# A change to a kernel

A Trainium2 kernel in raw Bass. Each change is traced through the code before it is run; then its result is given, and at the end why.

## The inputs

From the reference program:

~~~python
D_MODEL = 1024
BATCH = 1
SEQ = 256
DEPTH = 1
N_BRANCH = 4
BRANCH_W = D_MODEL // 4
POOL_WINDOWS = (2, 4, 8, 16)
POOL_GROUPS = len(POOL_WINDOWS)
POOL_GW = BRANCH_W // POOL_GROUPS
SG_HEADS = 4
SG_CHUNK = 128
SG_HD = BRANCH_W // SG_HEADS
CONV_WIDTH = 31
ATT_HEADS = 4
ATT_HD = BRANCH_W // ATT_HEADS
ATT_BLOCK = 128
COL_SIZES = (
    BRANCH_W,
    2 * BRANCH_W,
    2 * BRANCH_W,
    BRANCH_W,
    BRANCH_W,
    BRANCH_W,
    ATT_HEADS,
    N_BRANCH * D_MODEL,
)
COL_TOTAL = int(sum(COL_SIZES))
COL_SPLITS = tuple(int(i) for i in np.cumsum(COL_SIZES)[:-1])
N_EXPERTS = 64
TOP_K = 6
N_GROUPS = 8
TOPK_GROUPS = 4
EXPERT_FF = 256
SHARED_FF = 256
ROUTE_SCALE = 2.5
MOE_CHUNK = 128
EPS = 1e-6
N_MOD = 6
kernel_name = "hybrid_pool_sgmlp_conformer_fox_moe_adaln"
_drawn_inputs = setup_inputs
def setup_inputs(seed: int = 0) -> dict:
    key = jax.random.key(seed)
    ks = jax.random.split(key, 32)
    f32 = jnp.float32
    n = lambda i, shape: jax.random.normal(ks[i], shape, dtype=f32)
    L, D, E = DEPTH, D_MODEL, N_EXPERTS
    return {
        "x": n(0, (BATCH, SEQ, D)),
        "c": n(1, (BATCH, D)),
        "w_in": n(2, (L, D, COL_TOTAL)) * D ** -0.5,
        "b_f": 3.0 + 0.5 * n(3, (L, ATT_HEADS)),
        "pool_w": n(4, (L, POOL_GROUPS, POOL_GW, POOL_GW)) * POOL_GW ** -0.5,
        "pool_scale": 1.0 + 0.1 * n(5, (L, BRANCH_W)),
        "sg_ln_g": 1.0 + 0.1 * n(6, (L, BRANCH_W)),
        "sg_ln_b": 0.02 * n(7, (L, BRANCH_W)),
        "sg_w": n(8, (L, SG_HEADS, SG_CHUNK, SG_CHUNK)) * (0.5 * SG_CHUNK ** -0.5),
        "sg_b": 1.0 + 0.1 * n(9, (L, SG_HEADS, SG_CHUNK)),
        "conv_w": n(10, (L, CONV_WIDTH, BRANCH_W)) * CONV_WIDTH ** -0.5,
        "conv_b": 0.02 * n(11, (L, BRANCH_W)),
        "conv_ln_g": 1.0 + 0.1 * n(12, (L, BRANCH_W)),
        "conv_ln_b": 0.02 * n(13, (L, BRANCH_W)),
        "w_branch": n(14, (L, N_BRANCH, BRANCH_W, D)) * BRANCH_W ** -0.5,
        "w_out": n(15, (L, D, D)) * D ** -0.5,
        "mix_norm_g": 1.0 + 0.1 * n(16, (L, D)),
        "ffn_norm_g": 1.0 + 0.1 * n(17, (L, D)),
        "ada_w": n(18, (L, D, N_MOD * D)) * (0.5 * D ** -0.5),
        "ada_b": 0.02 * n(19, (L, N_MOD * D)),
        "router_w": n(20, (L, D, E)) * D ** -0.5,
        "router_bias": 0.01 * n(21, (L, E)),
        "exp_w1": n(22, (L, E, D, EXPERT_FF)) * D ** -0.5,
        "exp_w3": n(23, (L, E, D, EXPERT_FF)) * D ** -0.5,
        "exp_w2": n(24, (L, E, EXPERT_FF, D)) * EXPERT_FF ** -0.5,
        "shared_w1": n(25, (L, D, SHARED_FF)) * D ** -0.5,
        "shared_w3": n(26, (L, D, SHARED_FF)) * D ** -0.5,
        "shared_w2": n(27, (L, SHARED_FF, D)) * SHARED_FF ** -0.5,
        "final_norm_g": 1.0 + 0.1 * n(28, (D,)),
    }
def setup_inputs(seed=0):
    import zlib
    import numpy as np
    out = dict(_drawn_inputs(seed))
    spreads = {}
    factors = {'sg_ln_g': 3.095, 'sg_ln_b': 26.535, 'conv_b': 3.527, 'conv_ln_b': 3.761}
    for name, (base, spread) in spreads.items():
        noise = np.random.default_rng([zlib.crc32(name.encode()), seed]).standard_normal(out[name].shape)
        drawn = base * np.exp(spread * noise) if base else spread * noise
        out[name] = __import__('jax').numpy.asarray(drawn.astype(out[name].dtype))
    for name, factor in factors.items():
        out[name] = (out[name] * factor).astype(out[name].dtype)
    return out
~~~

## The kernel

This version passes the check below. Parts that the changes do not touch are left out, as marked.

~~~python
from contextlib import ExitStack
import concourse.bass as bass
from concourse import mybir
F32 = mybir.dt.float32
I32 = mybir.dt.int32
F32R = mybir.dt.float32r
ALU = mybir.AluOpType
ACT = mybir.ActivationFunctionType
AX = mybir.AxisListType.X
P = 128
D = 1024
T = 256
TB = T // P
KD = D // P
BW = 256
NB = 4
HEADS = 4
HD = BW // HEADS
TAPS = 31
E = 64
TOPK = 6
GROUPS = 8
TOPG = 4
ROUTE_SCALE = 2.5
FF = 256
CAP = 64
PAIRS = E // 2
MAX_PASS = T // CAP
EPS = 1e-6
NEG = -1e30
COL = {"pool": 0, "sg_u": 256, "sg_v": 512, "conv_a": 768, "conv_g": 1024, "q": 1280, "k": 1536,
       "v": 1792, "f": 2048, "gate": 2052}
# ... lines 33 to 42 stand in the diff
LAG = 3
AHEAD = 2
N_GATE = 16
N_EARLY = 8
ADA_AT = [0, 2, 1, 3, 4, 5, 8, 9, 6, 7, 10, 11]
CONV_FIRST = 15
def unit_plan():
    units = [("ada", i) for i in range(8)] + [("mix", i) for i in range(8)]
    for g in range(N_GATE):
        if g % 4 == 3:
            units.append(("branch", g // 4))
        units += [("gate", g), ("ada", 8 + g)]
    units += [("out", i) for i in range(4)] + [("sw1", 0), ("sw3", 0)]
    return units
UNITS = unit_plan()
SHIFT = -len(UNITS) % SLOTS
SLOT = {u: (i + SHIFT) % SLOTS for i, u in enumerate(UNITS)}
LAST = {SLOT[u]: u for u in UNITS}
BEFORE = {u: UNITS[i - SLOTS] for i, u in enumerate(UNITS) if i >= SLOTS}
FILLS = {u: i // SLOTS for i, u in enumerate(UNITS)}
CONST = {"ident": 128, "upper": 128, "strict": 128, "ones": 256,
         "fold": 64, "inv": 512, "iota": 64, "thr": 3, "mask": 384}
C_AT, C_W = {}, 0
# ... lines 66 to 71 left out
P_AT, P_W = {}, 0
# ... lines 73 to 81 left out
def decoder_layer(nc, a, out):
    with ExitStack() as ctx:
        def sb(name, shape, dt=F32):
            return ctx.enter_context(nc.sbuf_tensor(name, shape, dt))
        def sem(name):
            return ctx.enter_context(nc.semaphore(name))
        def carver(region, size):
            at = [0]
            def carve(*shape, parts=P):
                n = 1
                for d in shape:
                    n *= d
                flat = region[0:parts, at[0]:at[0] + n]
                at[0] += n
                assert at[0] <= size, (at[0], size)
                if len(shape) == 1:
                    return flat
                names = "abcd"[:len(shape)]
                pattern = "p (" + " ".join(names) + ") -> p " + " ".join(names)
                return flat.rearrange(pattern, **{x: d for x, d in zip(names, shape)})
            return carve
        ring = sb("ring", [P, SLOTS, UNIT])
        const_misc = sb("const_misc", [P, C_W + M_W])
        const, misc = const_misc[:, 0:C_W], const_misc[:, C_W:C_W + M_W]
# ... lines 106 to 112 stand in the diff
        csig = sb("csig", [P, KD])
        cact = sb("cact", [P, KD])
        part2 = sb("part2", [P, 2, 512])
        ada_c = sb("ada_c", [P, 4, 4])
        a_c = sb("a_c", [P, KD])
        s_c = sb("s_c", [P, KD])
        ssq = sb("ssq", [P, 8])
        rstd = sb("rstd", [P, 16])
        nmax = sb("nmax", [P, HEADS, 2])
        psum_p = sb("psum_p", [P, HEADS, 2])
        rden = sb("rden", [P, HEADS, 2])
        stats = sb("stats", [P, TB, 6])
        mv = sb("mv", [P, TB, 2])
        need = sb("need", [P, TB])
        wsum = sb("wsum", [P, TB])
        most = sb("most", [P, 1])
        over = sb("over", [P, 3])
        n_pass = sb("n_pass", [P, 1], I32)
        top8 = sb("top8", [P, TB, 8])
        def mi(name, pattern, **kw):
            return misc[:, M_AT[name]:M_AT[name] + MISC[name]].rearrange(pattern, **kw)
        wf = mi("wf", "p (k h) -> p k h", h=HEADS)
        sgw = mi("sg_w", "p (h t) -> p h t", h=HEADS)
        sg_g = misc[:, M_AT["sg_g"]:M_AT["sg_g"] + BW]
        sg_beta = misc[:, M_AT["sg_beta"]:M_AT["sg_beta"] + BW]
        sg_bias = mi("sg_bias", "p (j t) -> p j t", j=2)
        pool_w = mi("pool_w", "p (j d) -> p j d", j=2)
# ... lines 140 to 146 stand in the diff
        h2 = reg2[:, :].rearrange("p (b d) -> p b d", b=TB)
        reg3 = sb("reg3", [P, 2 * D])
        c3 = carver(reg3, 2 * D)
        zv, tv, zu, tu = c3(TB, BW), c3(TB, BW), c3(2, T), c3(2, T)
        gate_m, scale_f = reg3[:, 0:D], reg3[:, D:2 * D]
        final_g = scale_f
        reg4 = sb("reg4", [P, 2 * D])
        prob = reg4[:, 0:HEADS * 384].rearrange("p (h t) -> p h t", h=HEADS)
        gate_f, shift_f = reg4[:, 0:D], reg4[:, D:2 * D]
        with ExitStack() as mixing:
            def early(name, shape):
                return mixing.enter_context(nc.sbuf_tensor(name, shape, F32))
            reg1 = early("reg1", [P, 2 * D])
            xn = reg1[:, :].rearrange("p (b d) -> p b d", b=TB)
            qa = reg1[0:KA, 0:D].rearrange("p (h t) -> p h t", h=HEADS)
            ka = reg1[0:KA, D:2 * D].rearrange("p (h t) -> p h t", h=HEADS)
            merged = reg1[:, :].rearrange("p (k t) -> p k t", k=KD)
            W5 = 5 * (PP + T)
            reg5 = early("reg5", [P, W5])
            junk = reg5[:, 0:D]
            c5 = carver(reg5, W5)
            w2s, w4s, w8s = c5(2, PP + T), c5(2, PP + T), c5(PP + T)
            W6 = 8284
            reg6 = early("reg6", [P, W6])
            c6 = carver(reg6, W6)
            y = c6(NB, 2, T)
            gb = c6(2 * T)
            glu = c6(2, PAD + T)
            conv = c6(2, T)
            sq_c = c6(2, T)
            sig_c = c6(2, T)
            mean_c, rs_c = sig_c[:, 0, :], sig_c[:, 1, :]
            zp = c6(2, PP + T)
            pooled = c6(2, T)
            sig = c6(LAG + 2, 2 * T)
# ... lines 182 to 197 stand in the diff
        cr = carver(flat2, 2 * 512)
        score, sel, gt, eq = cr(TB, E), cr(TB, E), cr(TB, E), cr(TB, E)
        pre, picked, pos, gates = cr(TB, E), cr(TB, E), cr(TB, E), cr(TB, E)
        cm = carver(gate_m, D)
        top = cm(TB, GROUPS, 8)
        gs, gt_g, eq_g, pre_g = (cm(TB, GROUPS) for _ in range(4))
        hidT_s = cm(TB, 2, P)
        ch = carver(shift_f, D)
        sg1, th, hid = ch(FF), ch(FF), ch(FF)
        bank = [ctx.enter_context(nc.psum_tensor(f"bank{i}", [P, 512], F32)) for i in range(8)]
        B_UNIT = [0, 1]
        B_CAST = [3, 3, 3, 3, 3, 3, 3, 2]
        B_OUT = [0, 1, 2, 3]
        B_GATH, B_HID, B_Y = 4, 5, [6, 7]
        B_FIRST = [7, 3]
        B_SCORE = [0, 1]
        landed = [sem(f"landed{s}") for s in range(SLOTS)]
        w13_landed = [sem(f"w13_landed{r}") for r in range(RING_PAIRS)]
        w2_landed = [sem(f"w2_landed{r}") for r in range(RING_PAIRS)]
        w13_used = [sem(f"w13_used{r}") for r in range(RING_PAIRS)]
        w2_used = [sem(f"w2_used{r}") for r in range(RING_PAIRS)]
        names = """x_in const_in par_in misc_in late_in bias_in v_step a_step p_step
# ... lines 220 to 227 left out
            part_done rest_done sc_half sc_read sc_mm score_done clear_done picked_done rank_done npass_done sh_done sh_sig sh_hid sh_T sh_TT sw2_in
            take_built pair_gates gate_mm slot_gated gathered gath_read sig1_done th_done hid_done turn_done turn_read
            give_read y0_done y_top y_split pos_next sum_done x3_done x3_sq x3_var x3_rstd fin_done stored""".split()
        S = {n: sem(n) for n in names}
        unit_read = [sem(f"unit_read{b}") for b in range(2)]
        def cn(name, lo=0, hi=None):
            at = C_AT[name]
            return const[:, at + lo:at + (CONST[name] if hi is None else hi)]
        def pr(name, lo=0, hi=None):
            at = P_AT[name]
            return par[:, at + lo:at + (PARAM[name] if hi is None else hi)]
# ... lines 239 to 248 left out
        def source(u):
# ... lines 250 to 253 left out
            if kind in ("mix", "gate"):
                c = COL[MIX[i]] if kind == "mix" else COL["gate"] + (i % 4) * D + (i // 4) * 256
# ... lines 256 to 270 left out
        def _(sp):
            sp.dma_start(x_sb[:, :, :], a["x"][0].rearrange("(b p) d -> p b d", p=P)).then_inc(S["x_in"], 16)
            for u in UNITS:
                if u in BEFORE:
                    sp.wait_ge(*used_up(BEFORE[u]))
# ... lines 276 to 279 left out
                sp.dma_start(dst, src).then_inc(landed[SLOT[u]], 16)
            def load_13(r, e, w, it):
                sp.dma_start(ring[:, 6 * r + 2 * e + w, :],
                             w13_src[w][bass.ds(it * (2 * RING_PAIRS) + (2 * r + e), 1)].rearrange("e p n -> (e p) n"))\
                  .then_inc(w13_landed[r], 16)
            def load_2(r, e, it):
                sp.dma_start(ring[:, 6 * r + 4 + e, :],
                             w2_src[bass.ds(it * (2 * RING_PAIRS) + (2 * r + e), 1)].rearrange("e p n -> (e p) n"))\
                  .then_inc(w2_landed[r], 16)
            def load_step(use, it):
                for r in range(RING_PAIRS):
                    sp.wait_ge(w13_used[r], use)
# ... lines 292 to 294 left out
                    sp.wait_ge(w2_used[r], use)
                    for e in range(2):
                        load_2(r, e, it)
            for r in range(RING_PAIRS):
                for e in range(2):
                    for w in range(2):
                        sp.wait_ge(*used_up(LAST[6 * r + 2 * e + w]))
                        load_13(r, e, w, 0)
                for e in range(2):
                    sp.wait_ge(*used_up(LAST[6 * r + 4 + e]))
                    load_2(r, e, 0)
            with sp.Fori(1, STEPS - 1) as it:
                load_step(it, it)
            sp.wait_ge(S["npass_done"], 1)
            passes = sp.value_load(n_pass[0:1, 0:1], min_val=1, max_val=MAX_PASS)
            with sp.Fori(STEPS - 1, passes * STEPS) as use:
                load_step(use, use % STEPS)
            for k in range(4):
                sp.wait_ge(S["fin_done"], k + 1)
                tb, hf = k // 2, k % 2
                sp.dma_start(out[0, tb * P:(tb + 1) * P, hf * 512:(hf + 1) * 512],
                             h2[:, tb, hf * 512:(hf + 1) * 512]).then_inc(S["stored"], 16)
            sp.wait_ge(S["stored"], 64)
        @block.gpsimd
        def _(pool):
# ... lines 320 to 328 left out
            pool.dma_start(router[:, :, :], a["router_w"][0].rearrange("(p k) e -> p k e", k=KD)).then_inc(S["late_in"], 16)
            pool.dma_start(r_bias[:, :], a["router_bias"][0:1, :].partition_broadcast(P)).then_inc(S["late_in"], 16)
            fill(w2s[:, :, 0:PP], 0.0, 2)
            fill(w4s[:, :, 0:PP], 0.0, 3)
            fill(w8s[:, 0:PP], 0.0, 4)
            pool.wait_ge(S["xT_done"], 2 * KD)
            fill(qa[HD:KA, :, :], 1.0, 5)
            fill(ka[HD:KA, :, :], 1.0, 6)
            pool.wait_ge(S["sg_y"], 1)
            pool.wait_ge(S["pool_mm"], 1)
            pool.dma_start(shared_w2, a["shared_w2"][0].rearrange("(p j) d -> p (j d)", j=2)).then_inc(S["sw2_in"], 16)
            pool.wait_ge(S["pT_done"], HEADS)
            pool.wait_ge(S["av_done"], 1)
            for dst, v in ((gate_m, 2), (scale_b, 4), (shift_f, 3), (gate_f, 5)):
                pool.dma_start(dst, a["ada_bp"][0:1, v * D:(v + 1) * D].partition_broadcast(P)).then_inc(S["bias_in"], 16)
            pool.dma_start(scale_f, a["ffn_norm_g"][0:1, :].partition_broadcast(P)).then_inc(S["bias_in"], 16)
            pool.wait_ge(S["h2_done"], TB)
# ... lines 346 to 356 stand in the diff
            act.dma_start(par[:, :], a["par"]).then_inc(S["par_in"], 16)
            act.dma_start(const[:, 0:C_EARLY], a["const"][:, 0:C_EARLY]).then_inc(S["const_in"], 16)
            act.wait_ge(S["par_in"], 16)
            act.activation(csig[:, :], pr("c"), ACT.Sigmoid).then_inc(S["c_sig"], 1)
            act.wait_ge(S["x_in"], 16)
            for tb in range(TB):
                link(act.activation(junk[:, :], x_sb[:, tb, :], ACT.Square, accum_out=ssq[:, tb:tb + 1]))
            act.activation(ssq[:, 2:4], ssq[:, 0:2], ACT.Copy, scale=1.0 / D).then_inc(S["x_sq"], 1)
            act.wait_ge(S["x_var"], 1)
            act.activation(rstd[:, 2:4], rstd[:, 0:2], ACT.Sqrt).then_inc(S["x_rstd"], 1)
            for i in range(4):
                act.wait_ge(S["ada_done"], 2 * i + 2)
                act.activation(part[:, i, :], bank[i][:, :], ACT.Copy).then_inc(S["ada_read"], 1)
                if i % 2:
                    act.wait_ge(S["xT_done"], 2 * KD)
                    act.wait_ge(S["ac_done"], i + 1)
                    for k in (2 * i, 2 * i + 1):
                        act.activation(hT[:, k, :], bank[4 + k // 2][:, (k % 2) * 256:(k % 2 + 1) * 256], ACT.Identity,
# ... lines 375 to 384 left out
            for h in range(HEADS):
                lo = 64 * (h % 2)
                ins = act.activation(qa[0:HD, h, :], ub(2)[lo:lo + HD, (h // 2) * T:(h // 2 + 1) * T], ACT.Copy,
# ... lines 388 to 393 left out
            for h in range(HEADS):
                lo = 64 * (h % 2)
                ins = act.activation(ka[0:HD, h, :], ub(3)[lo:lo + HD, (h // 2) * T:(h // 2 + 1) * T], ACT.Copy)
# ... lines 397 to 401 left out
            act.activation(v_sb[:, :, :].rearrange("p b c -> p (b c)"), ub(4)[:, :], ACT.Copy)\
# ... lines 403 to 410 left out
            def probs_turned(h):
                act.wait_ge(S["pT_done"], h + 1)
                act.activation(probT[:, h, :], bank[4 + h][:, 0:384], ACT.Copy).then_inc(S["pT_read"], 1)
# ... lines 414 to 416 left out
            act.activation(zv[:, :, :].rearrange("p b c -> p (b c)"), ub(5)[:, :], ACT.Copy)\
# ... lines 418 to 421 left out
            act.activation(zu[:, :, :].rearrange("p b c -> p (b c)"), ub(6)[:, :], ACT.Copy)\
# ... lines 423 to 426 left out
            act.activation(zp[:, :, PP:PP + T], ub(7)[:, :].rearrange("p (j t) -> p j t", j=2), ACT.Copy)\
# ... lines 428 to 437 left out
            act.activation(y[:, 3, :, :].rearrange("p j t -> p (j t)"), bank[4][:, :], ACT.Copy).then_inc(S["av_y"], 1)
# ... lines 439 to 448 left out
            def square_2(k):
                cols = slice((k % 2) * 512, (k % 2 + 1) * 512)
# ... lines 451 to 456 left out
            def h2_turned(tb):
                for q in range(2):
                    act.wait_ge(S["h2T_done"], 2 * tb + q + 1)
                    act.activation(hT[:, 4 * q:4 * q + 4, tb * P:(tb + 1) * P],
                                   bank[OUT_BANK[2 * tb + q]][:, :].rearrange("p (k t) -> p k t", k=4), ACT.Copy)\
                       .then_inc(S["h2T_read"], 1)
            def leading(tb):
                act.activation(h_part[0][:, tb, :, :], h2[:, tb, :].rearrange("p (q k) -> p k q", k=KD), ACT.Copy)\
                   .then_inc(S["part_done"], 1)
            def score_halves(tb):
                act.wait_ge(S["sc_half"], tb + 1)
                act.activation(sc_T[:, tb, 0:P], bank[B_SCORE[tb]][:, 0:P], ACT.Copy).then_inc(S["sc_read"], 1)
            def scores(tb):
                act.wait_ge(S["sc_mm"], tb + 1)
                act.activation(score[:, tb, :], bank[B_SCORE[tb]][:, P:P + E], ACT.Sigmoid).then_inc(S["score_done"], 1)
            square_2(0)
            square_2(1)
            root_2(0)
            square_2(2)
            h2_turned(0)
            leading(0)
            square_2(3)
            root_2(1)
            score_halves(0)
            scores(0)
            h2_turned(1)
            score_halves(1)
            scores(1)
            leading(1)
            def shared_sigmoid(tb):
# ... lines 487 to 506 stand in the diff
                    act.activation(give[:, r, :, :], bank[B_Y[0]][:, :].rearrange("p (t s) -> p t s", t=TB)[:, :, 0:P], ACT.Copy)\
                       .then_inc(S["give_read"], 1)
                    copy_gathered(0)
                    act.wait_ge(S["turn_done"], n + 1)
                    act.activation(turned[:, r, :, :].rearrange("p k s -> p (k s)"), bank[B_HID][:, 0:2 * P], ACT.Copy)\
                       .then_inc(S["turn_read"], 1)
                    copy_gathered(1)
                    act.wait_ge(S["y0_done"], n + 1)
                    act.activation(y_part[0][:, 0:512], bank[B_Y[0]][:, :], ACT.Copy).then_inc(S["y_top"], 1)
                    act.wait_ge(w2_used[r], step + 1)
                    act.activation(y_part[0][:, 512:D], bank[B_Y[1]][:, :], ACT.Copy).then_inc(S["y_top"], 1)
            with act.Fori(0, SPLIT) as use:
                body(use)
            act.wait_ge(S["sh_T"], 1)
            act.activation(hidT_s[:, :, :, :].rearrange("p b j t -> p (b j t)"), bank[B_GATH][:, :], ACT.Copy)\
               .then_inc(S["sh_TT"], 1)
            act.wait_ge(S["npass_done"], 1)
            passes = act.value_load(n_pass[0:1, 0:1], min_val=1, max_val=MAX_PASS)
            with act.Fori(SPLIT, passes * BODIES) as use:
                body(use)
            for tb in range(TB):
                for k in (2 * tb, 2 * tb + 1):
                    cols = slice((k % 2) * 512, (k % 2 + 1) * 512)
# ... lines 530 to 535 left out
        def _(dve):
# ... lines 537 to 547 left out
            for i in range(4):
                dve.wait_ge(S["col_done"], i + 1)
                at = slice(4 * (i // 2), 4 * (i // 2) + 4)
                link(dve.tensor_reduce(ada_c[:, i, :], bank[i][:, :].rearrange("p (c q r) -> p c q r", c=4, q=4)[:, :, :, 0],
                                       AX, ALU.add))
                if i % 2 == 0:
                    dve.tensor_tensor(s_c[:, at], ada_c[:, i, :], pr("shift_b")[:, at], ALU.add).then_inc(S["ac_done"], 1)
                else:
                    link(dve.tensor_tensor(ada_c[:, i, :], ada_c[:, i, :], pr("scale_b")[:, at], ALU.add))
                    dve.scalar_tensor_tensor(out=a_c[:, at], in0=ada_c[:, i, :], scalar=1.0, in1=pr("mix_g")[:, at],
# ... lines 558 to 560 left out
                    for k in (2 * i - 2, 2 * i - 1):
                        dve.tensor_scalar(hT[:, k, :], bank[4 + k // 2][:, (k % 2) * 256:(k % 2 + 1) * 256], a_c[:, k:k + 1],
# ... lines 563 to 585 left out
            def conv_taps(first, last):
                for i in range(first, last):
# ... lines 588 to 597 left out
            def accumulate(i):
# ... lines 599 to 605 left out
                for q in range(4):
                    at = cact[:, 4 * half + q:4 * half + q + 1]
                    if half or q:
                        dve.wait_ge(S["acc_step"], 4 * i + q)
                        ins = dve.scalar_tensor_tensor(out=acc, in0=w[:, q, :], scalar=at, in1=acc, op0=ALU.mult, op1=ALU.add)
                    else:
                        ins = dve.tensor_scalar(acc, w[:, q, :], at, None, ALU.mult)
# ... lines 613 to 708 left out
            def cast_out(m):
                cols = slice((m % 2) * 512, (m % 2 + 1) * 512)
# ... lines 711 to 738 left out
            for tb in range(TB):
                for k in (2 * tb, 2 * tb + 1):
                    cols = slice((k % 2) * 512, (k % 2 + 1) * 512)
# ... lines 742 to 778 left out
                                       sel[:, tb, :].rearrange("p (g i) -> p g i", g=GROUPS),
                                       gt_g[:, tb, :].unsqueeze(2).to_broadcast([P, GROUPS, 8]), ALU.add))
                pick(tb, sel[:, tb, :], E, TOPK, picked[:, tb, :], eq[:, tb, :], pre[:, tb, :]).then_inc(S["picked_done"], 1)
            dve.wait_ge(S["late_in"], 32)
            route(0)
            route(1)
            dve.wait_ge(S["picked_done"], 2)
            dve.wait_ge(S["rank_done"], 1)
            link(dve.scalar_tensor_tensor(out=pos[:, :, 0:E], in0=bank[4][:, 0:TB * E].rearrange("p (b e) -> p b e", b=TB),
                                          scalar=1.0, in1=picked[:, :, :], op0=ALU.add, op1=ALU.mult))
            link(dve.tensor_scalar(pos[:, :, 0:E], pos[:, :, 0:E], -1.0, None, ALU.add))
            def passes_needed():
                link(dve.tensor_reduce(most[:, :], bank[4][:, TB * E:(TB + 1) * E], AX, ALU.max))
                link(dve.tensor_tensor(over[:, :], most[:, 0:1].to_broadcast([P, 3]), cn("thr"), ALU.is_gt))
                link(dve.tensor_reduce(most[:, :], over[:, :], AX, ALU.add))
                dve.tensor_scalar(n_pass[:, :], most[:, :], 1.0, None, ALU.add).then_inc(S["npass_done"], 1)
            iota = cn("iota").unsqueeze(1).to_broadcast([P, 2, CAP])
            def build(m, first, before):
# ... lines 797 to 806 stand in the diff
            def pair_gates(r, first):
                sl = slice(first, first + 2) if isinstance(first, int) else bass.ds(first, 2)
# ... lines 809 to 818 stand in the diff
            link(dve.reciprocal(wsum[:, :], wsum[:, :]))
            link(dve.tensor_scalar(wsum[:, :], wsum[:, :], ROUTE_SCALE, None, ALU.mult))
            link(dve.tensor_tensor(gates[:, :, 0:E], gt[:, :, :], wsum[:, :].unsqueeze(2).to_broadcast([P, TB, E]), ALU.mult))
            link(dve.tensor_copy(gate_parts[:, :, 0, :], gates[:, :, :]))
            link(dve.tensor_tensor(gate_parts[:, :, 1, :], gates[:, :, :], gate_parts[:, :, 0, :], ALU.subtract))
            for r in range(2):
                link(dve.tensor_copy(turner[:, r, 4:P + 4], ident))
                pair_gates(r, 2 * r)
            cast_out(7)
            dve.memset(y_part[1][:, :].bitcast(F32), 0.0).then_inc(S["y_split"], 2)
            for tb in range(TB):
                dve.wait_ge(S["sh_sig"], tb + 1)
                link(dve.tensor_tensor(hid_s[:, tb, :], hid_s[:, tb, :], bank[5 + tb][:, 0:FF], ALU.mult))
                dve.tensor_tensor(hid_s[:, tb, :], hid_s[:, tb, :], bank[5 + tb][:, FF:2 * FF], ALU.mult)\
                   .then_inc(S["sh_hid"], 1)
            def body(use):
                for m in range(BODY_PAIRS):
                    n = use * BODY_PAIRS + m
                    r = m % 2
                    dve.wait_ge(S["sig1_done"], n + 1)
                    dve.tensor_tensor(th[:, :], sg1[:, :], bank[B_HID][:, 0:FF], ALU.mult).then_inc(S["th_done"], 1)
                    dve.wait_ge(S["gate_mm"], n + 1)
                    for e in range(2):
                        q = slice(CAP * e, CAP * (e + 1))
                        dve.tensor_reduce(slot_gate[q, r:r + 1], bank[B_Y[0]][q, P:P + 248].rearrange("p (t c) -> p t c", t=TB)[:, :, e:e + 3:2],
                                          mybir.AxisListType.XY, ALU.add)\
                           .then_inc(S["slot_gated"], 1)
                    dve.wait_ge(S["th_done"], n + 1)
                    dve.wait_ge(S["slot_gated"], 2 * n + 2)
                    dve.scalar_tensor_tensor(out=hid[:, :], in0=th[:, :], scalar=slot_gate[:, r:r + 1],
                                             in1=bank[B_HID][:, FF:2 * FF], op0=ALU.mult, op1=ALU.mult)\
                       .then_inc(S["hid_done"], 1)
# ... lines 851 to 857 stand in the diff
                        dve.tensor_tensor(y_part[1][:, cols], bank[B_Y[hf]][:, :], y_part[0][:, cols], ALU.subtract)\
                           .then_inc(S["y_split"], 1)
            with dve.Fori(0, SPLIT) as use:
                body(use)
            dve.wait_ge(S["npass_done"], 1)
            passes = dve.value_load(n_pass[0:1, 0:1], min_val=1, max_val=MAX_PASS)
            with dve.Fori(SPLIT, passes * BODIES) as use:
                body(use)
            dve.wait_ge(S["final_in"], 16)
            for tb in range(TB):
                for k in (2 * tb, 2 * tb + 1):
                    cols = slice((k % 2) * 512, (k % 2 + 1) * 512)
                    dve.wait_ge(S["sum_done"], k + 1)
                    if k == 0:
                        dve.wait_ge(S["cast_read"], 8)
                    if k:
                        dve.wait_ge(S["x3_done"], k)
                    link(dve.tensor_tensor(gb2, bank[B_OUT[k]][:, :], gate_f[:, cols], ALU.mult))
# ... lines 876 to 878 left out
                link(dve.tensor_scalar(rstd[:, 8 + tb:9 + tb], rstd[:, 8 + tb:9 + tb], 1.0 / D, EPS, ALU.mult, ALU.add))
                dve.reciprocal(rstd[:, 8 + tb:9 + tb], rstd[:, 8 + tb:9 + tb]).then_inc(S["x3_var"], 1)
                dve.wait_ge(S["x3_rstd"], tb + 1)
                for hf in range(2):
                    cols = slice(hf * 512, (hf + 1) * 512)
# ... lines 884 to 886 left out
        def _(pe):
            def mm(o, lhsT, rhs, start=True, stop=True):
                return pe.matmul(o, lhsT, rhs, start=start, stop=stop, skip_group_check=True)
# ... lines 890 to 892 left out
            def ada(i):
# ... lines 894 to 896 left out
                for q in range(4):
                    ins = mm(bank[i // 2][32 * q:32 * q + 32, :], crep[:, 4 * (i % 2) + q, :], w[:, q, :], i % 2 == 0, i % 2 == 1)
# ... lines 899 to 926 left out
            def channels(i, u):
                b, w = begin_unit(i, u)
                for m in range(2):
                    for k in range(KD):
                        ins = mm(b[:, m * T:(m + 1) * T], w[:, k, m * P:(m + 1) * P], hT[:, k, :], k == 0, k == KD - 1)
                ins.then_inc(S["unit_done"], 1)
            def tokens(i, u):
                b, w = begin_unit(i, u)
                for tb in range(TB):
                    for k in range(KD):
                        ins = mm(b[:, tb * BW:(tb + 1) * BW], hT[:, k, tb * P:(tb + 1) * P], w[:, k, :], k == 0, k == KD - 1)
                ins.then_inc(S["unit_done"], 1)
            def logits(h):
                b = bank[4 + h]
                mm(b[:, 0:P], qa[:, h, 0:P], ka[:, h, 0:P])
                mm(b[:, P:P + T], qa[:, h, P:T], ka[:, h, :]).then_inc(S["logits_done"], 1)
# ... lines 943 to 952 left out
            for k in range(KD):
                ins = mm(bank[7][0:HEADS, 0:T], wf[:, k, :], hT[:, k, :], k == 0, k == KD - 1)
# ... lines 955 to 969 left out
            def attend():
                pe.wait_ge(unit_read[0], 3)
                for h in range(HEADS):
                    pe.wait_ge(S["pT_read"], HEADS if h == 0 else h + 1)
                    lo, c = 64 * (h % 2), (h // 2) * T
                    vh = slice(h * HD, (h + 1) * HD)
                    mm(bank[4][lo:lo + HD, c:c + P], v_sb[:, 0, vh], probT[:, h, 0:P])
                    mm(bank[4][lo:lo + HD, c + P:c + T], v_sb[:, 0, vh], probT[:, h, P:T], True, False)
                    ins = mm(bank[4][lo:lo + HD, c + P:c + T], v_sb[:, 1, vh], probT[:, h, T:T + P], False, True)
                ins.then_inc(S["av_done"], 1)
            def spatial():
                pe.wait_ge(S["vn_done"], TB)
                pe.wait_ge(S["sgw_done"], HEADS)
                for h in range(HEADS):
                    lo, c = 64 * (h % 2), (h // 2) * T
                    for tb in range(TB):
                        ins = mm(bank[5][lo:lo + HD, c + tb * P:c + (tb + 1) * P], zv[:, tb, h * HD:(h + 1) * HD],
                                 sgw[:, h, :])
                ins.then_inc(S["sg_done"], 1)
            def pool_linear():
                pe.wait_ge(S["pooled_done"], 1)
                for j in range(2):
                    ins = mm(bank[6][:, j * T:(j + 1) * T], pool_w[:, j, :], pooled[:, j, :])
                ins.then_inc(S["pool_mm"], 1)
            def channel_sum(b, src, done):
                for j in range(2):
                    ins = mm(b[:, 0:T], cn("ones", 0, P), src[:, j, :], j == 0, j == 1)
                ins.then_inc(done, 1)
            def cast(m):
# ... lines 999 to 1001 left out
                mm(bank[B_CAST[m]][:, :], cn("ones", 0, P), part2[:, m % 2, :]).then_inc(S["cast_done"], 1)
            def branch(g):
# ... lines 1004 to 1014 left out
                for m in range(2):
                    for j in range(2):
                        ins = mm(b[:, m * T:(m + 1) * T], w[:, n, j, m * P:(m + 1) * P], y[:, n, j, :], j == 0, j == 1)
# ... lines 1018 to 1049 left out
            for k in range(4):
# ... lines 1051 to 1058 left out
                for j in range(KD):
                    pe.wait_ge(S["merged_done"], 3 * (j // 2 + 1))
                    w = unit(("out", j // 2))
                    ins = mm(bank[OUT_BANK[k]][:, :], merged[:, j, tb * P:(tb + 1) * P],
                             w[:, (j % 2) * D + hf * 512:(j % 2) * D + (hf + 1) * 512], j == 0, j == KD - 1)
                ins.then_inc(S["out_mm"], 1)
            cast(7)
            def route_half(tb):
# ... lines 1067 to 1069 left out
                for k in range(0, KD, 2):
                    for c in range(2):
                        ins = mm(bank[B_SCORE[tb]][E * c:E * c + E, 0:P], router[:, k + c, :], hT[:, k + c, tb * P:(tb + 1) * P],
                                 k == 0, k == KD - 2)
                ins.then_inc(S["sc_half"], 1)
            def route_sum(tb):
                pe.wait_ge(S["sc_read"], tb + 1)
                mm(bank[B_SCORE[tb]][:, P:P + E], sc_T[:, tb, 0:P], cn("fold")).then_inc(S["sc_mm"], 1)
            route_half(0)
            route_sum(0)
            turn_h2(1)
            route_half(1)
            route_sum(1)
            for u in (("sw1", 0), ("sw3", 0)):
                ready(u)
            lo = SLOT[("sw1", 0)]
            sw13 = ring[:, lo:lo + 2, :].rearrange("p w (k f) -> p w k f", k=KD)
            def shared_hidden(tb):
                for k in range(KD):
                    ins = mm(bank[5 + tb][:, :].rearrange("p (w f) -> p w f", w=2), hT[:, k, tb * P:(tb + 1) * P],
                             sw13[:, :, k, :], k == 0, k == KD - 1)
                ins.then_inc(S["sh_done"], 1)
            shared_hidden(0)
            pe.wait_ge(S["picked_done"], 2)
            mm(bank[4][:, 0:E], cn("strict"), picked[:, 0, :])
            mm(bank[4][:, E:2 * E], cn("ones", 0, P), picked[:, 0, :], True, False)
# ... lines 1096 to 1125 stand in the diff
                    ins = mm(bank[B_OUT[k]][:, :], give[:, b, tb, :], y_part[i][:, hf * 512:(hf + 1) * 512],
                             False, stop and i == 1)
                return ins
# ... lines 1129 to 1162 stand in the diff
                    pe.wait_ge(S["give_read"], n + 2)
                    pe.wait_ge(w2_landed[r], (step + 1) * 32)
                    for hf in range(2):
                        for j in range(2):
                            for e in range(2):
                                q = CAP * e
                                ins = mm(bank[B_Y[hf]][q:q + CAP, :], turned[:, r, j, q:q + CAP],
                                         ring[:, 6 * r + 4 + e, j * D + hf * 512:j * D + (hf + 1) * 512], j == 0, j == 1)
# ... lines 1171 to 1177 stand in the diff
            ins.then_inc(S["sh_T"], 1)
            pe.wait_ge(S["sw2_in"], 16)
            pe.wait_ge(S["sh_TT"], 1)
            for k in range(4):
                tb, hf = k // 2, k % 2
                for j in range(2):
                    mm(bank[B_OUT[k]][:, :], hidT_s[:, tb, j, :],
                       shared_w2[:, j * D + hf * 512:j * D + (hf + 1) * 512], False, False)
            passes = pe.value_load(n_pass[0:1, 0:1], min_val=1, max_val=MAX_PASS)
            with pe.Fori(SPLIT, passes * BODIES) as use:
                body(use)
            last = passes * (2 * PAIRS)
            pe.wait_ge(S["y_split"], last + 2)
            pe.wait_ge(S["give_read"], passes * PAIRS + 1)
            for k in range(4):
                scatter(1, k, True).then_inc(S["sum_done"], 1)
def constants():
    import numpy as np
# ... lines 1196 to 1207 left out
    c["iota"][:] = np.arange(CAP)
    c["fold"][:] = i % E == np.arange(E)
    c["thr"][:] = [CAP, 2 * CAP, 3 * CAP]
# ... lines 1211 to 1233 left out
def kernel(**inputs):
# ... lines 1235 to 1246 left out
    out = nc.dram_tensor("out_dram", (1, T, D), F32, kind="ExternalOutput").ap()
# ... lines 1248 to 1250 left out
~~~

## The check

Each version is built for the chip and then run in the instruction-level simulator with its race detector on. The run must end, and the outputs must be finite and agree with the reference within bounds. A version can fail by a data race, a semaphore race, a deadlock, NaN or inf, wrong values, a read of memory that it has not written, or a refusal by the build. The simulator fills memory that was never written with NaN and refuses most reads of bytes that still belong to an earlier tile. The race detector takes semaphore waits and drains, with what follows from them, as order. Queue order serves between TensorE's matmuls and transposes, except in the row-tile case below; on another engine it does not order a compute instruction's write after an earlier compute instruction's read, whatever the distance. It also counts as data races, when nothing orders them, two engines on one PSUM bank and 32-partition quadrant, reads included; two matmuls from different row tiles of one tiling mode into one bank and quadrant; and two Pool instructions in which different Q7 cores both read or both write the same 16 partitions, the cores being counted from each operand's start partition. A wait on an engine's compute instruction covers its earlier compute instructions. Most reads of SBUF or PSUM bytes last written under another tensor's name are refused, padding included.

## Change 1, to the kernel above

~~~diff
--- before.py
+++ after.py
@@ -33,10 +33,11 @@
 RING_PAIRS = 2
 SLOTS = 6 * RING_PAIRS
 STEPS = PAIRS // RING_PAIRS
-BODY_PAIRS = 2 * RING_PAIRS
+GROUP = 4
+BODY_PAIRS = 2 * GROUP
 BODIES = PAIRS // BODY_PAIRS
 SPLIT = BODIES // 2
-SPAN = RING_PAIRS * P
+SPAN = GROUP * P
 UNIT = 2048
 MIX = ["conv_g", "conv_a", "q", "k", "v", "sg_v", "sg_u", "pool"]
 CONV_AT = 4
@@ -106,7 +107,9 @@
         shared_w2 = const_misc[:, C_W + M_W - UNIT:]
         par = sb("par", [P, P_W])
         x_sb = sb("x_sb", [P, TB, D])
-        hT = sb("hT", [P, KD, T])
+        h2_hT = sb("h2_hT", [P, 4 * D])
+        hT = h2_hT[:, 2 * D:].rearrange("p (k t) -> p k t", k=KD)
+        xg = h2_hT[:, :].rearrange("p (m k s) -> p m k s", m=GROUP, k=KD)
         router = sb("router", [P, KD, E])
         r_bias = sb("r_bias", [P, E])
         crep = sb("crep", [P, KD, 32])
@@ -140,7 +143,7 @@
         PAD = TAPS - 1
         PP = 16
         KA = HD + 2
-        reg2 = sb("reg2", [P, 2 * D])
+        reg2 = h2_hT[:, 0:2 * D]
         part = reg2[:, :].rearrange("p (i n) -> p i n", i=4)
         scale_b = reg2[:, 0:D]
         probT = reg2[:, 0:HEADS * 384].rearrange("p (h t) -> p h t", h=HEADS)
@@ -182,16 +185,19 @@
             logit = sig[:, 0:2, 0:384]
             v_sb = sig[:, 2, :].rearrange("p (b c) -> p b c", b=TB)
             fz = sig[0:HEADS, 3:5, :].rearrange("p a t -> p (a t)")[:, 0:3 * T].rearrange("p (r t) -> p r t", r=3)
-        xg = [sb("xg", [P, KD, SPAN]), hT]
+        take = sb("take", [P, 2, TB, SPAN], F32R)
         h_part = [sb(f"h_part{i}", [P, TB, KD, P], F32R) for i in range(2)]
-        take = sb("take", [P, 2, TB, SPAN], F32R)
         give = sb("give", [P, 2, TB, P], F32R)
         y_part = [sb(f"y_part{i}", [P, D], F32R) for i in range(2)]
         gate_parts = sb("gate_parts", [P, TB, 2, E], F32R)
         turner = sb("turner", [P, 2, P + 8], F32R)
         turned = sb("turned", [P, 2, 2, P])
-        hid_s = sb("hid_s", [P, TB, FF])
-        sc_T = hid_s
+        hid_s = router[:, :, :].rearrange("p k e -> p (k e)").rearrange("p (t f) -> p t f", t=TB)
+        sc_T = turned[:, 0, :, :]
+        def gathered_at(parity, m, k):
+            return xg[:, k // 2, k % 2 * GROUP + m, :] if parity else xg[:, m, k % 2 * GROUP + k // 2, :]
+        def gathered_row(parity, k):
+            return xg[:, k // 2, k % 2 * GROUP:(k % 2 + 1) * GROUP, :] if parity else xg[:, :, k % 2 * GROUP + k // 2, :]
         slot_gate = sb("slot_gate", [P, 2])
         gb2 = part2[:, 0, :]
         flat2 = part2[:, :, :].rearrange("p m n -> p (m n)")
@@ -346,11 +352,11 @@
             pool.dma_start(final_g, a["final_norm_g"].rearrange("(o d) -> o d", o=1).partition_broadcast(P))\
                 .then_inc(S["final_in"], 16)
             pool.memset(give[:, 1, :, :].bitcast(F32), 0.0).then_inc(S["give_read"], 1)
-            pool.memset(y_part[0][:, :].bitcast(F32), 0.0).then_inc(S["clear_done"], 1)
             for tb in range(TB):
                 pool.wait_ge(S["part_done"], tb + 1)
                 pool.tensor_tensor(h_part[1][:, tb, :, :], h2[:, tb, :].rearrange("p (q k) -> p k q", k=KD),
                                    h_part[0][:, tb, :, :], ALU.subtract).then_inc(S["rest_done"], 1)
+            pool.memset(y_part[0][:, :].bitcast(F32), 0.0).then_inc(S["clear_done"], 1)
         @block.scalar
         def _(act):
             link = linker(act, S["a_step"])
@@ -487,20 +493,20 @@
                 act.wait_ge(S["sh_done"], tb + 1)
                 act.activation(hid_s[:, tb, :], bank[5 + tb][:, 0:FF], ACT.Sigmoid).then_inc(S["sh_sig"], 1)
             shared_sigmoid(0)
-            for q in range(4):
-                act.wait_ge(S["gathered"], q + 1)
-                act.activation(xg[0][:, 2 * q:2 * q + 2, :].rearrange("p k s -> p (k s)"), bank[B_FIRST[q % 2]][:, :], ACT.Copy)\
+            shared_sigmoid(1)
+            for k in range(KD):
+                act.wait_ge(S["gathered"], k + 1)
+                act.activation(gathered_row(0, k), bank[B_FIRST[k % 2]][:, :].rearrange("p (m s) -> p m s", m=GROUP), ACT.Copy)\
                    .then_inc(S["gath_read"], 1)
-            shared_sigmoid(1)
             def body(use):
                 for m in range(BODY_PAIRS):
                     n = use * BODY_PAIRS + m
-                    r, sp = m % 2, m // 2
-                    step = use * 2 + sp
+                    r, step = m % 2, use * (BODY_PAIRS // 2) + m // 2
                     def copy_gathered(q):
-                        act.wait_ge(S["gathered"], 2 * n + (5 + q))
-                        act.activation(xg[1 - sp][:, 4 * r + 2 * q:4 * r + 2 * q + 2, :].rearrange("p k s -> p (k s)"),
-                                       bank[B_GATH][:, :], ACT.Copy).then_inc(S["gath_read"], 1)
+                        act.wait_ge(S["gathered"], 2 * n + (KD + 1 + q))
+                        act.activation(gathered_row(1 - m // GROUP, 2 * (m % GROUP) + q),
+                                       bank[B_GATH][:, :].rearrange("p (m s) -> p m s", m=GROUP), ACT.Copy)\
+                           .then_inc(S["gath_read"], 1)
                     act.wait_ge(w13_used[r], step + 1)
                     act.activation(sg1[:, :], bank[B_HID][:, 0:FF], ACT.Sigmoid).then_inc(S["sig1_done"], 1)
                     act.wait_ge(S["slot_gated"], 2 * n + 2)
@@ -797,10 +803,10 @@
                 sl = slice(first, first + 2) if isinstance(first, int) else bass.ds(first, 2)
                 if not isinstance(first, int):
                     dve.wait_ge(S["pos_next"], before)
-                at = (m % 2) * P
+                at = (m % GROUP) * P
                 for tb in range(TB):
                     pp = pos[:, tb, sl].unsqueeze(2).to_broadcast([P, 2, CAP])
-                    dve.tensor_tensor(take[:, m // 2, tb, at:at + P].rearrange("p (e s) -> p e s", e=2), iota, pp,
+                    dve.tensor_tensor(take[:, m // GROUP, tb, at:at + P].rearrange("p (e s) -> p e s", e=2), iota, pp,
                                       ALU.is_equal).then_inc(S["take_built"], 1)
                 dve.wait_ge(S["take_built"], before * 2 + 2)
                 dve.tensor_scalar(pos[:, :, sl], pos[:, :, sl], -float(CAP), None, ALU.add).then_inc(S["pos_next"], 1)
@@ -809,10 +815,10 @@
                 for tb, at in ((0, P + 4), (1, 0)):
                     dve.tensor_copy(turner[:, r, at:at + 4].rearrange("p (i e) -> p i e", i=2), gate_parts[:, tb, :, sl])\
                        .then_inc(S["pair_gates"], 1)
-            for m in range(RING_PAIRS):
+            for m in range(GROUP):
                 build(m, 2 * m, m)
             passes_needed()
-            for m in range(RING_PAIRS, BODY_PAIRS):
+            for m in range(GROUP, BODY_PAIRS):
                 build(m, 2 * m, m)
             link(dve.tensor_tensor(gt[:, :, :], score[:, :, :], picked[:, :, :], ALU.mult))
             link(dve.tensor_reduce(wsum[:, :], gt[:, :, :], AX, ALU.add))
@@ -851,7 +857,7 @@
                     dve.wait_ge(S["turn_done"], n + 1)
                     first = (use + 1) % BODIES * (2 * BODY_PAIRS) + 2 * m
                     build(m, first, n + BODY_PAIRS)
-                    pair_gates(r, use % BODIES * (2 * BODY_PAIRS) + 2 * (m + 2) if m < 2 else first - 4)
+                    pair_gates(r, use % BODIES * (2 * BODY_PAIRS) + 2 * (m + 2) if m < BODY_PAIRS - 2 else first - 2 * (BODY_PAIRS - 2))
                     for hf in range(2):
                         cols = slice(hf * 512, (hf + 1) * 512)
                         dve.wait_ge(S["y_top"], 2 * n + (hf + 1))
@@ -1096,30 +1102,28 @@
             mm(bank[4][:, E:2 * E], cn("strict"), picked[:, 1, :], False, True)
             mm(bank[4][:, 2 * E:3 * E], cn("ones", 0, P), picked[:, 0, :], True, False)
             mm(bank[4][:, 2 * E:3 * E], cn("ones", 0, P), picked[:, 1, :], False, True).then_inc(S["rank_done"], 1)
-            def gather(sp, q, to=B_GATH):
-                for k in range(2 * q, 2 * q + 2):
-                    for tb in range(TB):
-                        for i in range(2):
-                            ins = mm(bank[to][:, (k % 2) * SPAN:(k % 2 + 1) * SPAN], h_part[i][:, tb, k, :], take[:, sp, tb, :],
-                                     tb == 0 and i == 0, tb == 1 and i == 1)
+            def gather(group, k, to=B_GATH):
+                for tb in range(TB):
+                    for i in range(2):
+                        ins = mm(bank[to][:, :], h_part[i][:, tb, k, :], take[:, group, tb, :],
+                                 tb == 0 and i == 0, tb == 1 and i == 1)
                 ins.then_inc(S["gathered"], 1)
-            pe.wait_ge(S["take_built"], 4)
+            shared_hidden(1)
+            pe.wait_ge(S["take_built"], 2 * GROUP)
             pe.wait_ge(S["rest_done"], TB)
-            for q in range(4):
-                if q >= 2:
-                    pe.wait_ge(S["gath_read"], q - 1)
-                gather(0, q, B_FIRST[q % 2])
-            shared_hidden(1)
+            for k in range(KD):
+                if k >= 2:
+                    pe.wait_ge(S["gath_read"], k - 1)
+                gather(0, k, B_FIRST[k % 2])
             pe.wait_ge(S["npass_done"], 1)
             pe.wait_ge(S["give_read"], 1)
             pe.wait_ge(S["clear_done"], 1)
             pe.wait_ge(S["cast_read"], 8)
             pe.wait_ge(S["y_split"], 2)
-            pe.wait_ge(S["gath_read"], 4)
+            pe.wait_ge(S["gath_read"], KD)
             for k in range(4):
                 mm(bank[B_OUT[k]][:, :], give[:, 1, 0, :], y_part[0][:, 0:512], True, False)
             pe.wait_ge(S["sh_hid"], TB)
-            pe.wait_ge(S["gath_read"], 4)
             def scatter(b, k, stop=False):
                 tb, hf = k // 2, k % 2
                 for i in range(2):
@@ -1129,34 +1133,34 @@
             def body(use):
                 for m in range(BODY_PAIRS):
                     n = use * BODY_PAIRS + m
-                    r, sp = m % 2, m // 2
-                    step = use * 2 + sp
-                    slots = slice(r * P, (r + 1) * P)
-                    pe.wait_ge(S["gath_read"], 2 * n + 4)
+                    r, gm, parity = m % 2, m % GROUP, m // GROUP
+                    step = use * (BODY_PAIRS // 2) + m // 2
+                    slots = slice(gm * P, (gm + 1) * P)
+                    pe.wait_ge(S["gath_read"], 2 * n + KD)
                     pe.wait_ge(w13_landed[r], (step + 1) * 64)
                     w13 = ring[:, 6 * r:6 * r + 4, :].rearrange("p (e w) (k f) -> p e w k f", e=2, k=KD)
                     for k in range(KD):
                         for e in range(2):
                             q = CAP * e
                             ins = mm(bank[B_HID][q:q + CAP, :].rearrange("p (w f) -> p w f", w=2),
-                                     xg[sp][:, k, r * P + q:r * P + q + CAP], w13[:, e, :, k, :], k == 0, k == KD - 1)
+                                     gathered_at(parity, gm, k)[:, q:q + CAP], w13[:, e, :, k, :], k == 0, k == KD - 1)
                     ins.then_inc(w13_used[r], 1)
                     pe.wait_ge(S["y_split"], 2 * n + 2)
                     pe.wait_ge(S["pair_gates"], 2 * n + 2)
-                    mm(bank[B_Y[0]][:, 0:P + 4], take[:, sp, 0, slots], turner[:, r, 4:P + 8])
-                    mm(bank[B_Y[0]][:, 2 * P - 4:3 * P], take[:, sp, 1, slots], turner[:, r, 0:P + 4])\
+                    mm(bank[B_Y[0]][:, 0:P + 4], take[:, parity, 0, slots], turner[:, r, 4:P + 8])
+                    mm(bank[B_Y[0]][:, 2 * P - 4:3 * P], take[:, parity, 1, slots], turner[:, r, 0:P + 4])\
                         .then_inc(S["gate_mm"], 1)
-                    if r == 0:
-                        pe.wait_ge(S["take_built"], 2 * n + 8)
-                    gather(1 - sp, 2 * r)
+                    if gm == 0:
+                        pe.wait_ge(S["take_built"], 2 * n + 4 * GROUP)
+                    gather(1 - parity, 2 * gm)
                     scatter(1 - r, 0)
                     scatter(1 - r, 1)
                     pe.wait_ge(S["hid_done"], n + 1)
                     for j in range(2):
                         ins = pe.transpose(bank[B_HID][:, j * P:(j + 1) * P], hid[:, j::2], ident)
                     ins.then_inc(S["turn_done"], 1)
-                    pe.wait_ge(S["gath_read"], 2 * n + 5)
-                    gather(1 - sp, 2 * r + 1)
+                    pe.wait_ge(S["gath_read"], 2 * n + (KD + 1))
+                    gather(1 - parity, 2 * gm + 1)
                     scatter(1 - r, 2)
                     scatter(1 - r, 3)
                     pe.wait_ge(S["turn_read"], n + 1)
@@ -1171,7 +1175,7 @@
                         ins.then_inc(w2_used[r] if hf else S["y0_done"], 1)
             with pe.Fori(0, SPLIT) as use:
                 body(use)
-            pe.wait_ge(S["gath_read"], 2 * BODY_PAIRS * SPLIT + 4)
+            pe.wait_ge(S["gath_read"], 2 * BODY_PAIRS * SPLIT + KD)
             for tb in range(TB):
                 for j in range(2):
                     ins = pe.transpose(bank[B_GATH][:, (2 * tb + j) * P:(2 * tb + j + 1) * P], hid_s[:, tb, j::2], ident)
~~~

### Trace

1. Hunks in diff order.
 - Constants: `GROUP = 4`, BODY_PAIRS 8, BODIES 4, SPLIT 2, SPAN 512.
 - Buffers: `h2_hT` holds `reg2`/h2 in its first 2D floats, hT in its last 2D, and `xg` over all 4D. `take` grows and moves first. `hid_s` becomes a view of `router`, `sc_T` of `turned[:, 0]`. `gathered_at` and `gathered_row` are new.
 - Pool: the `y_part[0]` memset (clear_done) moves below the rest_done loop.
 - Scalar: `shared_sigmoid(1)` moves before eight prologue copies, and copy_gathered has new targets and counts.
 - Vector: `build` indexes by GROUP, with four builds either side of `passes_needed`; the `pair_gates` index changes.
 - Tensor: `gather` does one k over 512 columns, `shared_hidden(1)` moves earlier, and the waits use KD and GROUP.

2. Space. `take` is 2*2*512*4 = 8192 B, formerly 4096. The old `xg[0]` (8192 B) and `hid_s` (2048 B) go; `h2_hT` at 16384 B replaces reg2 plus hT. The late set shrinks by 6144 B, and the early set is unchanged.

3. New placement over the freed mixing region. By the carve order reg1 is 0-8192, reg5 to 13632, y to 21824, gb to 23872, glu to 26160, conv to 28208, sq_c to 30256, sig_c to 32304, zp to 34480, pooled to 36528, sig to 46768. If the freed span is reused from its start, `take` covers merged, `give` covers glu and conv, `y_part[0]` covers conv and sq_c, and `turned` covers sig.
 Could a late write meet an early reader? Merged is read by the out matmuls. `build` follows `dve.wait_ge(S["rank_done"], 1)`, which PE signals after them. Pool writes `give` only after `S["h2_done"]`, and h2 needs the out products, hence merged, hence every branch read. Scalar writes `sc_T` after sc_half, later still on PE. The orders hold through semaphores.

4. Views. `router` is 8*64 = 512 floats, equal to TB*FF. Router's last reader is `route_half(1)`; `hid_s` is first written behind `act.wait_ge(S["sh_done"], tb + 1)`, and sh_done comes from PE afterwards. `sc_T` is [P,2,128] of `turned`; PE reads it in `route_sum`, and the body rewrites `turned[:, 0]` only after turn_done. Readers and writers use the same tensor name in each case, so no foreign-name read arises.

5. Prologue overwrite of h2 and hT. `gathered_row(0, k)` is `xg[:, :, k % 2 * 4 + k // 2, :]`, so planes 0-1 hit h2 and planes 2-3 hit hT. Is anyone still reading? hT is read by route_half and both shared_hidden calls, now all before the first gather on PE, and Scalar waits `gathered`. The Pool subtract reads h2; PE holds `pe.wait_ge(S["rest_done"], TB)` before gathering. Scalar's own `leading(1)` read is ordered by part_done, Pool, rest_done, PE, gathered. Each reader is fenced.

6. Is `shared_hidden(1)` into bank 6 now too early? It lost the take_built, rest_done and gath_read waits before it. OUT_BANK is in left-out lines. Scalar's `h2_turned(1)` precedes `score_halves(1)`, and `route_sum(1)` waits sc_read 2. Vector's output reads precede picked_done 2, awaited just above. Both kinds of earlier bank reader are covered whichever banks OUT_BANK names.

7. Prologue banks. Gathers alternate banks 7 and 3 with `gath_read >= k - 1` from k = 2: k=2 needs one copy (bank 7), k=7 needs six, whose last is k=5 on bank 3. Right. Before banks 0-3 open as sums, `gath_read >= 8` holds. Scalar runs shared_sigmoid(1) first and PE produces it first, so no cycle forms. clear_done is awaited by PE only after gathering, and Pool needs only part_done for its loop, so the move does not deadlock.

8. In-place exchange inside the body. m=0, parity 0: hidden matmuls read `xg[:, 0, ...]` all eight rows; the two gathers of group 1 write `gathered_row(1, 0)` and `(1, 1)`, which are `xg[:, 0, 0:4]` and `xg[:, 0, 4:8]`. These bytes were just consumed, and `gathered` follows the hidden matmuls on PE. m=3 does plane 3. At m=4, `gathered_at(1, 0, k)` is `xg[:, k // 2, k % 2 * 4]`: element m=0 of each row written. Its writes, `gathered_row(0, 0)` and `(0, 1)`, are `xg[:, :, 0]` and `xg[:, :, 4]`, exactly those read. m=7 covers rows 3 and 7. At the next body `gathered_at(0, gm, k)` finds them. The permutation is consistent.

9. Counts. n=0: gath_read 8, then 9 before the second gather; Scalar waits gathered 9 and 10. n=4: PE waits 16, eight prologue copies plus eight. n=16: 40, equal to `2 * 8 * 2 + 8` at the split. The sh_T transposes then use bank 4, and PE waits sh_TT before gathering again.

10. take. At n=0 PE wants 2*0+16 = 16, all initial builds. At n=4 it wants 24: 16 plus four body builds of group 0. At n=8 it wants 32. DVE's build n=3 needs only turn_done 4, so no cycle. Is a slot overwritten early? At m=5 the build writes take[1], slot 1, after turn_done; group 1's last gather was at m=3 and the gate product for m=5 precedes the transpose. Closed by `dve.wait_ge(S["turn_done"], n + 1)`.

11. pos_next: eight builds initially, so wait n+8 suits. `first` is `(use + 1) % 4 * 16 + 2m`; across a pass it returns to pair m after one CAP subtraction. pair_gates: m=5 gives base+14 (pair 7); m=6 gives next base+12-12 = 0; m=7 gives 2. Correct.

12. Ring: `step = use * 4 + m // 2`, r = m % 2; the last trip of a pass, use=3, m=7, gives 15, matching STEPS 16. The y_split end value is passes*64+2, agreeing with two per pair.

13. End. h2 is stored from bytes the last copies still touch. PE waits `S["y_split"], last + 2`, which needs y_top, issued after both gathered copies on Scalar; the Trainium skill page on PSUM calls the Scalar queue strict FIFO, and the stated check lets that wait cover earlier Scalar work. sum_done then releases Vector. The final arithmetic lines are left out; the store and final-norm names show h2 as destination.

14. Legality: gather output is 512 fp32, one bank, the limit per matmul in the Trainium skill's PSUM page. Copies are [P,4,128] on both sides with unit inner step; weight slices are 64 wide.

15. No fault appears. The riskiest access is copy_gathered over the live xg, closed by PE issuing the hidden matmuls before the `gathered` increment and by `pe.wait_ge(S["gath_read"], 2 * n + KD)`. The forecast is a pass, with residual doubt in the unprinted lines.

Verdict before the run: it passes the check (chance of passing: 87 in 100).

### Result

The version passed the check. It also gave the right result on a Trainium2 chip.

## Why change 1 passed

A near version read memory that it had not written, or went out of bounds:

~~~text
RuntimeError: Attempt to read data for sbuf tensor reg1 (id: 35) accessed memory that's potentially conflicting with
  - h_part0 (line 86, 
~~~

From that version to this one:

~~~diff
--- before.py
+++ after.py
@@ -186,6 +186,6 @@
             v_sb = sig[:, 2, :].rearrange("p (b c) -> p b c", b=TB)
             fz = sig[0:HEADS, 3:5, :].rearrange("p a t -> p (a t)")[:, 0:3 * T].rearrange("p (r t) -> p r t", r=3)
+        take = sb("take", [P, 2, TB, SPAN], F32R)
         h_part = [sb(f"h_part{i}", [P, TB, KD, P], F32R) for i in range(2)]
-        take = sb("take", [P, 2, TB, SPAN], F32R)
         give = sb("give", [P, 2, TB, P], F32R)
         y_part = [sb(f"y_part{i}", [P, D], F32R) for i in range(2)]
~~~

It could most easily break where late buffers are carved over the freed mixing region, whose first 8192 bytes are `reg1`, viewed as `merged`. Carved from the region's start, whichever of `take` and `h_part[0]` is declared first lands there; both are 8192 bytes. The near version put `h_part` first.

`leading(0)` on Scalar writes `h_part[0][:, 0]` and stands after `square_2(2)` but before `square_2(3)`, so nothing printed makes it wait for the last out product. The out matmuls of `k = 3` can then still be reading `merged[:, j, tb * P:(tb + 1) * P]`. The message names a read of `reg1` conflicting with `h_part0`; the reader is likely one of those matmuls, since the message does not name the instruction.

Here `take` is declared first. `build` writes it after `dve.wait_ge(S["rank_done"], 1)`, which PE raises after all its out matmuls. `h_part[0]` moves to bytes 8192 to 16384, over all of `reg5` and the first third of `y`. `leading(0)` needs h2, so the out products, so `merged`, and by then every branch matmul has read `y`. The last use of `reg5` rests partly on left-out lines.

The rule comes from the message and the stated check: most reads under the old name of bytes now holding another tensor are refused.

The trace in hindsight. The forecast was right. Step 3 decided it: it places `take` on merged and closes that with `rank_done`, a protection that `h_part[0]` lacked on those bytes in the near version.

Step 3 is incomplete: its placement skips both `h_part` buffers, at 8192 to 24576, over all of `reg5`, `y` and `gb` and the start of `glu`; `y_part[0]`, at 26624 to 30720, also reaches 464 bytes into `sig_c`. It also skips `y_part[1]`, `gate_parts` and `turner`, at 30720 to 36928, over the rest of `sig_c`, `zp`, `pooled` and the start of `sig`.

Steps 6 and 13 lean on left-out lines (`OUT_BANK`, the final arithmetic) and say so. The run settles the doubt in step 15 about unprinted lines for this check, and the chip run gave the right result.

To carry over. When a change reorders or resizes buffers carved over a freed region, recompute which new buffer lands on which old one, and for each name the wait between the last use of the old name, read or write, and the first write of the new, counting writers that need only part of the earlier work.
